# A change to a kernel

A Trainium2 kernel in Tile. Each change is traced through the code before it is run; then its result is given, and at the end why.

## The reference

~~~python
import math
import jax, jax.numpy as jnp
from jax import lax
import numpy as np
D_MODEL = 1024
BATCH = 1
SEQ = 512
DEPTH = 2
CHUNK = 64
POOL_WIDTH = D_MODEL // 2
POOL_WINDOWS = (2, 4, 8, 16)
N_POOL_GROUPS = len(POOL_WINDOWS)
POOL_GROUP = POOL_WIDTH // N_POOL_GROUPS
ATTN_WIDTH = D_MODEL - POOL_WIDTH
HEAD_DIM = 64
N_HEADS = ATTN_WIDTH // HEAD_DIM
ROPE_DIM = HEAD_DIM // 4
ROPE_THETA = 500000.0
IDX_HEADS = 8
IDX_DIM = 64
IDX_ROPE_DIM = IDX_DIM // 4
TOPK_MAX = 256
Q_BLOCK = 64
D_FF = 4 * D_MODEL
EPS = 1e-6
SPLITS = (POOL_WIDTH, ATTN_WIDTH, ATTN_WIDTH, ATTN_WIDTH, IDX_HEADS * IDX_DIM, IDX_DIM, IDX_HEADS)
IN_WIDTH = sum(SPLITS)
SPLIT_POINTS = tuple(int(v) for v in np.cumsum(SPLITS)[:-1])
kernel_name = "hymba_pool_dsa_sandwich_trunk"
def rms_norm(x, g):
    xf = x.astype(jnp.float32)
    y = xf * lax.rsqrt(jnp.mean(xf * xf, axis=-1, keepdims=True) + EPS)
    return (y * g.astype(jnp.float32)).astype(x.dtype)
def rope_partial(x, pos, rot_dim):
    half = rot_dim // 2
    inv = ROPE_THETA ** (-jnp.arange(half, dtype=jnp.float32) / half)
    ang = pos.astype(jnp.float32)[..., None] * inv
    cos = jnp.cos(ang)[:, :, None, :]
    sin = jnp.sin(ang)[:, :, None, :]
    x1 = x[..., :half].astype(jnp.float32)
    x2 = x[..., half:rot_dim].astype(jnp.float32)
    rot = jnp.concatenate([x1 * cos - x2 * sin, x2 * cos + x1 * sin], axis=-1)
    return jnp.concatenate([rot.astype(x.dtype), x[..., rot_dim:]], axis=-1)
def pool_mixer(u, w_pool, pool_scale):
    B, S, _ = u.shape
    ug = u.reshape(B, S, N_POOL_GROUPS, POOL_GROUP)
    cs = jnp.cumsum(ug.astype(jnp.float32), axis=1)
    t = jnp.arange(S)
    outs = []
    for g, w in enumerate(POOL_WINDOWS):
        c = cs[:, :, g]
        lagged = jnp.pad(c, ((0, 0), (w, 0), (0, 0)))[:, :S]
        cnt = jnp.minimum(t + 1, w).astype(jnp.float32)[None, :, None]
        outs.append((c - lagged) / cnt - ug[:, :, g].astype(jnp.float32))
    d = jnp.stack(outs, axis=2).astype(u.dtype)
    y = jnp.einsum('bsgc,gcd->bsgd', d, w_pool)
    return y.reshape(B, S, POOL_WIDTH) * pool_scale
def dsa_attention(q, k, v, iq, ik, iw, topk):
    B, S = q.shape[0], q.shape[1]
    n_blocks = S // Q_BLOCK
    key_chunk = jnp.arange(S) // CHUNK
    ik32 = ik.astype(jnp.float32)
    def block(i):
        start = i * Q_BLOCK
        qb = lax.dynamic_slice_in_dim(q, start, Q_BLOCK, axis=1)
        iqb = lax.dynamic_slice_in_dim(iq, start, Q_BLOCK, axis=1).astype(jnp.float32)
        iwb = lax.dynamic_slice_in_dim(iw, start, Q_BLOCK, axis=1).astype(jnp.float32)
        q_chunk = (start + jnp.arange(Q_BLOCK)) // CHUNK
        allowed = key_chunk[None, :] <= q_chunk[:, None]
        logits = jnp.einsum('bqhd,bsd->bqhs', iqb, ik32) * (IDX_DIM ** -0.5)
        score = jnp.einsum('bqh,bqhs->bqs', iwb, jax.nn.relu(logits))
        score = jnp.where(allowed[None], score, -jnp.inf)
        top_val, top_idx = lax.top_k(score, topk)
        valid = jnp.isfinite(top_val)
        kg = jax.vmap(lambda kk, idx: kk[idx])(k, top_idx)
        vg = jax.vmap(lambda vv, idx: vv[idx])(v, top_idx)
        s = jnp.einsum('bqhd,bqkhd->bqhk', qb.astype(jnp.float32), kg.astype(jnp.float32)) * (HEAD_DIM ** -0.5)
        s = jnp.where(valid[:, :, None, :], s, -jnp.inf)
        p = jax.nn.softmax(s, axis=-1)
        o = jnp.einsum('bqhk,bqkhd->bqhd', p, vg.astype(jnp.float32))
        return o.astype(q.dtype)
    out = lax.map(block, jnp.arange(n_blocks))
    return jnp.transpose(out, (1, 0, 2, 3, 4)).reshape(B, S, N_HEADS * HEAD_DIM)
def setup_inputs(seed: int = 0) -> dict:
    key = jax.random.key(seed)
    ks = jax.random.split(key, 12)
    f32 = jnp.float32
    def gain(k):
        return 1.0 + 0.02 * jax.random.normal(k, (DEPTH, D_MODEL), f32)
    x = jax.random.normal(ks[0], (BATCH, SEQ, D_MODEL), f32)
    positions = jnp.broadcast_to(jnp.arange(SEQ, dtype=jnp.int32)[None, :], (BATCH, SEQ)).astype(jnp.int32)
    return {
        "x": x,
        "positions": positions,
        "g_pre_mix": gain(ks[1]),
        "w_in": jax.random.normal(ks[2], (DEPTH, D_MODEL, IN_WIDTH), f32) * D_MODEL ** -0.5,
        "w_pool": jax.random.normal(ks[3], (DEPTH, N_POOL_GROUPS, POOL_GROUP, POOL_GROUP), f32) * POOL_GROUP ** -0.5,
        "pool_scale": 1.0 + 0.02 * jax.random.normal(ks[4], (DEPTH, POOL_WIDTH), f32),
        "w_out": jax.random.normal(ks[5], (DEPTH, D_MODEL, D_MODEL), f32) * D_MODEL ** -0.5,
        "g_post_mix": gain(ks[6]),
        "g_pre_ffn": gain(ks[7]),
        "w_ff1": jax.random.normal(ks[8], (DEPTH, D_MODEL, D_FF), f32) * D_MODEL ** -0.5,
        "w_ff2": jax.random.normal(ks[9], (DEPTH, D_FF, D_MODEL), f32) * D_FF ** -0.5,
        "g_post_ffn": gain(ks[10]),
    }
def reference(x, positions, g_pre_mix, w_in, w_pool, pool_scale, w_out, g_post_mix,
              g_pre_ffn, w_ff1, w_ff2, g_post_ffn):
    B, S, _ = x.shape
    topk = min(TOPK_MAX, S // 4)
    for l in range(DEPTH):
        h = rms_norm(x, g_pre_mix[l])
        proj = h @ w_in[l]
        u_pool, q, k, v, iq, ik, iw = jnp.split(proj, SPLIT_POINTS, axis=-1)
        q = rope_partial(q.reshape(B, S, N_HEADS, HEAD_DIM), positions, ROPE_DIM)
        k = rope_partial(k.reshape(B, S, N_HEADS, HEAD_DIM), positions, ROPE_DIM)
        v = v.reshape(B, S, N_HEADS, HEAD_DIM)
        iq = rope_partial(iq.reshape(B, S, IDX_HEADS, IDX_DIM), positions, IDX_ROPE_DIM)
        ik = rope_partial(ik[:, :, None, :], positions, IDX_ROPE_DIM)[:, :, 0, :]
        iw = iw * (IDX_HEADS ** -0.5)
        a_out = pool_mixer(u_pool, w_pool[l], pool_scale[l])
        b_out = dsa_attention(q, k, v, iq, ik, iw, topk)
        mix = jnp.concatenate([a_out, b_out], axis=-1) @ w_out[l]
        x = x + rms_norm(mix, g_post_mix[l])
        h = rms_norm(x, g_pre_ffn[l])
        f = jnp.square(jax.nn.relu(h @ w_ff1[l])) @ w_ff2[l]
        x = x + rms_norm(f, g_post_ffn[l])
    return x
_drawn_inputs = setup_inputs
def setup_inputs(seed=0):
    import zlib
    import numpy as np
    out = dict(_drawn_inputs(seed))
    spreads = {}
    factors = {'pool_scale': 9.402,
     'g_pre_ffn': 2.922,
     'g_post_ffn': 9.391,
     'g_pre_mix': 2.849,
     'g_post_mix': 3.01}
    for name, (base, spread) in spreads.items():
        noise = np.random.default_rng([zlib.crc32(name.encode()), seed]).standard_normal(out[name].shape)
        drawn = base * np.exp(spread * noise) if base else spread * noise
        out[name] = __import__('jax').numpy.asarray(drawn.astype(out[name].dtype))
    for name, factor in factors.items():
        out[name] = (out[name] * factor).astype(out[name].dtype)
    return out
~~~

## The kernel

This version passes the check below. Parts that the changes do not touch are left out, as marked.

~~~python
import math
from contextlib import ExitStack
import numpy as np
import concourse.bass as bass
import concourse.tile as tile
from concourse import mybir
from concourse.masks import make_identity
from concourse._compat import with_exitstack
F32 = mybir.dt.float32
F32R = mybir.dt.float32r
I32 = mybir.dt.int32
AF = mybir.ActivationFunctionType
OP = mybir.AluOpType
P = 128
S = 512
NT = S // P
D = 1024
KC = D // P
# ... lines 19 to 26 left out
WINDOWS = (2, 4, 8, 16)
IDX_W = 584
WMAX = 584
# ... lines 30 to 35 stand in the diff
def mod_2pi_pieces(value, bits, count):
    out, rest = [], value
    for _ in range(count):
        if rest == 0.0:
            out.append(0.0)
            continue
        e = math.floor(math.log2(abs(rest))) - bits + 1
        piece = round(rest / 2.0 ** e) * 2.0 ** e
        out.append(piece)
        rest -= piece
    return out
def two_pi_exact():
    from fractions import Fraction
    return 2 * Fraction(314159265358979323846264338327950288419716939937510, 10 ** 50)
def centred_pieces(power, bits, count):
    from fractions import Fraction
    tp = two_pi_exact()
    if power is None:
        rest = tp
    else:
        v = Fraction(2 ** power)
        rest = v - round(v / tp) * tp
    out = []
    for _ in range(count):
        f = abs(float(rest))
        e = math.floor(math.log2(f)) - bits + 1
        unit = Fraction(2) ** e
        piece = round(rest / unit) * unit
# ... lines 64 to 72 stand in the diff
        self.n_load = self.n_split = 0
        self.raw = {}
        self.split_engine = lambda i: "pool"
    def add(self, src, r0, nrows, c0, ncols):
        ids = []
        for r in range(r0, r0 + nrows, 2 * P):
            k = len(self.loads)
            n = min(2, (r0 + nrows - r) // P)
            self.loads.append((src, r, n, c0, ncols))
            for j in range(n):
                ids.append(len(self.chunks))
                self.chunks.append((k, j, ncols))
        return ids
    def start(self):
        for _ in range(NRAW):
            self._load()
        for _ in range(NWS):
            self._split()
    def _load(self):
        if self.n_load >= len(self.loads):
            return
        src, r, n, c0, ncols = self.loads[self.n_load]
# ... lines 95 to 108 stand in the diff
        raw = self.raw[k][:, j, :n]
# ... lines 110 to 117 stand in the diff
    def get(self, i):
        assert i < self.n_split, (i, self.n_split)
        return self.tiles[i]
    def done(self):
        self._split()
@with_exitstack
# ... lines 124 to 144 stand in the diff
        return t4p.tile([P, 1024], F32R, name=name, tag="t4")
# ... lines 146 to 161 stand in the diff
        p["idx"] = ws.add(w_in[l], 0, D, OFF_I, IDX_W)
        p["k"] = ws.add(w_in[l], 0, D, OFF_K, 512)
# ... lines 164 to 175 stand in the diff
                p["ff1", b] = ws.add(w_ff1[l], 0, D, 512 * b, 512)
            for hf in range(2):
                p["ff2", g, hf] = ws.add(w_ff2[l], 1024 * g, 1024, 512 * hf, 512)
        plan.append(p)
    gains = {}
# ... lines 181 to 187 stand in the diff
    identf = cst.tile([P, P], F32, name="identf")
    make_identity(nc, identf)
    ident = cst.tile([P, P], F32R, name="ident")
    dve.tensor_copy(ident, identf)
    neg_half = cst.tile([P, 1], F32, name="neg_half")
    pool.memset(neg_half, -0.5)
    recip = cst.tile([P, 16], F32, name="recip")
# ... lines 195 to 208 stand in the diff
        invt = cst.tile([P, 1, 8], F32, name="invt")
        for j in range(8):
            pool.memset(invt[:, 0, j:j + 1], float(inv[j]))
        shp = [P, NT, 8]
        buf = t4p.tile([P, 8, NT, 8], F32, name="ropebuf", tag="t4")
        ang, m1, m2, nn, tv, a2, a3, a4 = [buf[:, i] for i in range(8)]
        dve.tensor_tensor(ang, posf.to_broadcast(shp), invt.to_broadcast(shp), op=OP.mult)
        def nearest(dst, src, e):
            magic = 1.5 * 2.0 ** (23 + e)
            dve.tensor_scalar(dst, src, magic, None, op0=OP.add)
            dve.tensor_scalar(dst, dst, magic, None, op0=OP.subtract)
        def madd(acc, src, c):
            dve.scalar_tensor_tensor(acc, src, c, acc, op0=OP.mult, op1=OP.add)
        nearest(m1, ang, 21)
        dve.tensor_tensor(tv, ang, m1, op=OP.subtract)
        nearest(m2, tv, 11)
        dve.tensor_tensor(tv, tv, m2, op=OP.subtract)
        dve.tensor_scalar(m1, m1, 2.0 ** -21, None, op0=OP.mult)
        dve.tensor_scalar(m2, m2, 2.0 ** -11, None, op0=OP.mult)
# ... lines 228 to 243 left out
        for hf in range(2):
# ... lines 245 to 257 left out
    def pre_norm(t, gain):
# ... lines 259 to 262 left out
        rs = rstd_of([ss])
        for hf in range(2):
            c = slice(512 * hf, 512 * hf + 512)
            dve.scalar_tensor_tensor(h[:, c], xs[t][:, c], rs, gain[:, c], op0=OP.mult, op1=OP.mult)
            ps = pm("hT")
# ... lines 268 to 270 left out
            hi = A[:, 0, 4 * hf:4 * hf + 4, t * P:(t + 1) * P]
# ... lines 272 to 274 left out
    def post_norm(t, halves, gain):
        big = t8("pn").bitcast(F32)
        ss = small(2, "ss2")
        for hf in range(2):
            act.activation(big[:, 512 * hf:512 * hf + 512], halves[hf], AF.Square,
                           accum_out=ss[:, hf:hf + 1])
        rs = rstd_of([ss[:, 0:1], ss[:, 1:2]])
        for hf in range(2):
# ... lines 283 to 286 left out
    def mm3(ps, lhs, rhs, first, last):
        for i, (a, b) in enumerate(PASSES):
            pe.matmul(ps, lhs(a), rhs(b), start=first and i == 0, stop=last and i == 2)
    def tok(t):
        return slice(t * P, (t + 1) * P)
# ... lines 292 to 299 left out
    def heads_stacked(dst_hl, row, heads):
        r = row.rearrange("p (h o d) -> p h o d", o=1, d=HD)
        act.activation(dst_hl[:, :, 0:1], r, AF.Copy)
        dve.tensor_tensor(dst_hl[:, :, 1:2], r, dst_hl[:, :, 0:1].bitcast(F32), op=OP.subtract)
    def heads_doubled(dst, row, heads):
        r = row.rearrange("p (h o d) -> p h o d", o=1, d=HD).to_broadcast([P, heads, 2, HD])
        act.activation(dst[:, 0], r, AF.Copy)
        dve.tensor_tensor(dst[:, 1], r, dst[:, 0].bitcast(F32), op=OP.subtract)
    def transposed(dst, srcs, eng):
        ps = pm("tr", F32R)
        n = len(srcs)
        for j, s_ in enumerate(srcs):
            pe.transpose(ps[:, j * P:(j + 1) * P], s_, ident)
        pv = ps[:, :n * P].rearrange("p (a b) -> p a b", a=n)
        if eng == "act":
            act.activation(dst, pv, AF.Copy)
        else:
            dve.tensor_copy(dst, pv)
    def fl(ap):
        return ap.rearrange("p a b -> p (a b)")
    for t in range(NT):
        pre_norm(t, gains["pre_mix", 0])
    for l in range(DEPTH):
# ... lines 323 to 332 stand in the diff
        work, iqS = {}, {}
        score = {}
        for t in range(NT):
            n = P * (t + 1)
            banks = [psg.tile([P, 512], F32, name="pi", tag="pg")[:, :292] for _ in range(2)]
            for kc in range(KC):
                w = ws.get(p["idx"][kc])
                for hf in range(2):
                    mm3(banks[hf], lambda a: A[:, a, kc, tok(t)],
                        lambda b: w[:, b, 292 * hf:292 * hf + 292], kc == 0, kc == KC - 1)
                if t == NT - 1:
                    ws.done()
            row = t2("irow")
            act.activation(row[:, 0:292], banks[0], AF.Copy)
            act.activation(row[:, 292:576], banks[1][:, 0:284], AF.Copy)
            iw = small(8, "iw")
            act.activation(iw, banks[1][:, 284:292], AF.Copy, scale=float(np.float32(8 ** -0.5)))
            rope(row[:, :576], t, 9)
            hl = t4("ihl")
            hs = hl[:, :].rearrange("p (h a d) -> p h a d", h=8, a=2)
            heads_stacked(hs, row[:, 0:512], 8)
            ikh = t4("ikh")[:, 0:256].rearrange("p (a h o d) -> p a h o d", a=2, h=1, o=2)
            heads_doubled(ikh, row[:, 512:576], 1)
            iq = t4("iqS").rearrange("p (h n) -> p h n", h=8)
            for g in range(2):
                transposed(iq[:, 4 * g:4 * g + 4], [hl[:, (4 * g + j) * P:(4 * g + j + 1) * P] for j in range(4)],
                           "act" if g else "dve")
            transposed(ikD[:, :, tok(t)], [ikh[:, a].rearrange("p h o d -> p (h o d)") for a in range(2)], "act")
# ... lines 361 to 367 stand in the diff
                act.activation(r, ps, AF.Relu, scale=0.125)
                if h == 0:
                    dve.tensor_scalar(acc, r, iw[:, 0:1], 0.0, op0=OP.mult, op1=OP.add)
                else:
                    dve.scalar_tensor_tensor(acc, r, iw[:, h:h + 1], acc, op0=OP.mult, op1=OP.add)
            pool.memset(acc[0:64, n - 64:n], NOT_ALLOWED)
        bias = {}
        def select(t):
            n = P * (t + 1)
            acc = score[t]
            b = wkp.tile([P, n], F32, name=f"bias{t}", tag=f"bias{t}")
            bias[t] = b
            if n > TOPK:
                m8 = small(8, "m8")
                for i in range(TOPK // 8):
                    src = acc if i == 0 else b
                    dve.max(m8, src)
                    dve.match_replace(b, m8, src, REPLACED)
                dve.tensor_scalar(b, b, 2.0 * NOT_ALLOWED, None, op0=OP.is_le)
            else:
                dve.tensor_scalar(b, acc, 0.9 * NOT_ALLOWED, None, op0=OP.is_gt)
            dve.scalar_tensor_tensor(b, acc, 0.0, b, op0=OP.mult, op1=OP.is_lt)
            dve.tensor_scalar(b, b, 1.0, MASKED, op0=OP.subtract, op1=OP.mult)
        def rows_block(ids, evac):
            banks = [pg() for _ in range(NT)]
            for kc in range(KC):
                w = ws.get(ids[kc])
                for t in range(NT):
                    mm3(banks[t], lambda a: A[:, a, kc, tok(t)], lambda b: w[:, b, :512],
                        kc == 0, kc == KC - 1)
                ws.done()
            for t in range(NT):
                evac(t, banks[t])
        def evac_k(t, ps):
            row = t2("krow")[:, :512]
            act.activation(row, ps, AF.Copy)
            rope(row, t, H)
            hl = t4("khl")
            heads_stacked(hl.rearrange("p (h a d) -> p h a d", h=8, a=2), row, 8)
            for g in range(2):
                transposed(kS[:, 4 * g:4 * g + 4, tok(t)],
                           [hl[:, (4 * g + j) * P:(4 * g + j + 1) * P] for j in range(4)],
                           "act" if g else "dve")
        def evac_q(t, ps):
# ... lines 412 to 419 stand in the diff
        def evac_v(t, ps):
# ... lines 421 to 474 stand in the diff
                    st = small(4, "st")
                    dve.tensor_tensor_reduce(s, ps, bias[t], 1.0, -3.0e38, OP.add, OP.max, st[:, 0:1])
                    dve.tensor_scalar(st[:, 1:2], st[:, 0:1], -0.125, None, op0=OP.mult)
                    act.activation(s, s, AF.Exp, scale=0.125, bias=st[:, 1:2], accum_out=st[:, 2:3])
                    dve.reciprocal(st[:, 3:4], st[:, 2:3])
                    dve.tensor_scalar(s, s, st[:, 3:4], None, op0=OP.mult)
                    pt = pm("pt")
                    for c in range(nk):
                        pe.transpose(pt[:, c * P:(c + 1) * P], s[:, c * P:(c + 1) * P], identf)
# ... lines 484 to 523 stand in the diff
        facc = None
        for g in range(4):
# ... lines 526 to 553 stand in the diff
                        w = ws.get(ids[kc])
                        for j in range(4):
                            mm3(banks[j], lambda a: w[:, a, j * P:(j + 1) * P], lambda b: A[:, b, kc, :],
                                kc == 0, kc == KC - 1)
                        ws.done()
                    for j in range(4):
                        evac_f(j, banks[j], slice(0, S))
            if facc is None:
                facc = c0p.tile([P, NT, D], F32, name="facc", tag="c0")
            for hf in range(2):
                ids = p["ff2", g, hf]
                cs = slice(512 * hf, 512 * hf + 512)
                banks = [pg() for _ in range(NT)]
                last = g == 3 and hf == 1
# ... lines 568 to 574 stand in the diff
                    ws.done()
                if last:
                    for t in range(NT):
                        for c in range(4, KC):
                            step(c, t)
                            if t == NT - 1:
                                ws.done()
                for t in range(NT):
                    if g == 0:
                        act.activation(facc[:, t, cs], banks[t], AF.Copy)
                    else:
                        dve.tensor_tensor(facc[:, t, cs], banks[t], facc[:, t, cs], op=OP.add)
        for t in range(NT):
            post_norm(t, [facc[:, t, 0:512], facc[:, t, 512:1024]], gains["post_ffn", l])
# ... lines 589 to 595 stand in the diff
    import concourse.bacc as bacc
    from concourse.bass_utils import run_bass_kernel_spmd
    nc = bacc.Bacc("TRN2", target_bir_lowering=False, num_devices=1, dynamic_dma_scratch_size=1024)
    arrays, args = {}, []
    for name in _INS:
        a = np.ascontiguousarray(inputs[name])
        arrays[f"in_{name}_dram"] = a
        args.append(nc.dram_tensor(f"in_{name}_dram", a.shape, mybir.dt.from_np(a.dtype),
                                   kind="ExternalInput").ap())
    args.append(nc.dram_tensor("out_0_dram", (1, S, D), F32, kind="ExternalOutput").ap())
    with tile.TileContext(nc) as tc:
        hymba_trunk(tc, *args)
    r = run_bass_kernel_spmd(nc, [arrays], core_ids=[0])
    return r.results[0]["out_0_dram"]
~~~

## The check

Each version is built for the chip and then run in the instruction-level simulator with its race detector on. The run must end, and the outputs must be finite and agree with the reference within bounds. A version can fail by a data race, a semaphore race, a deadlock, NaN or inf, wrong values, a read of memory that it has not written, or a refusal by the build. The simulator fills memory that was never written with NaN and refuses most reads of bytes that still belong to an earlier tile. Tile gives a tile its slot at its first write; tiles of one tag take their slots in the order in which the code first writes them, while other ready work may be reordered; a deadlock over slots is found when the kernel is built.

## Change 1, to the kernel above

~~~diff
--- before.py
+++ after.py
@@ -30,6 +30,7 @@
 OFF_POOL, OFF_Q, OFF_K, OFF_V, OFF_I = 0, 512, 1024, 1536, 2048
 NWS = 8
 NRAW = 2
+OUT_ORDER = (0, 1, 2, 3, 4, 5, 6, 7)
 REPLACED = -3.0e38
 NOT_ALLOWED = -1.0e38
 MASKED = 1.0e30
@@ -64,9 +65,189 @@
         out.append(float(piece))
         rest -= piece
     return out
+class Planner:
+    LATENCY = {("pe", "pe"): 0, ("pe", "act"): 197, ("pe", "dve"): 197,
+               ("act", "act"): 34, ("act", "dve"): 152, ("act", "pe"): 377, ("act", "pool"): 170,
+               ("dve", "dve"): 127, ("dve", "act"): 128, ("dve", "pe"): 362, ("dve", "pool"): 203,
+               ("pool", "pool"): 102, ("pool", "dve"): 74, ("pool", "act"): 100, ("pool", "pe"): 309}
+    DMA_LANDS = 1600
+    CELL = 64
+    def __init__(self, nc):
+        self.nc = nc
+        self.ops = []
+        self.writer, self.readers = {}, {}
+        self.rings, self.before, self.first = {}, {}, {}
+        self.touched = {}
+    def engine(self, name, real):
+        return _Recorder(self, name, real)
+    def new_tile(self, ring, bufs, ap):
+        tiles = self.rings.setdefault(ring, [])
+        name = ap.tensor.name
+        self.before[name] = (tiles[-bufs] if len(tiles) >= bufs else None, tiles[-1] if tiles else None)
+        self.touched[name] = []
+        tiles.append(name)
+    def cells(self, ap):
+        name = ap.tensor.name
+        if name not in self.touched:
+            return None, ()
+        dims = list(ap.ap)
+        step = dims[0][0]
+        start, off = divmod(ap.offset, step) if step else (0, ap.offset)
+        rows = dims[0][1]
+        halves = (0, 1) if rows > 64 else ((1,) if start >= 64 else (0,))
+        offs = [off]
+        for st, n in dims[1:-1]:
+            offs = [o + st * i for o in offs for i in (range(n) if st else (0,))]
+        st, n = dims[-1] if len(dims) > 1 else (1, 1)
+        width = 1 + abs(st) * (n - 1)
+        out = set()
+        for o in offs:
+            for c in range(o // self.CELL, (o + width - 1) // self.CELL + 1):
+                for h in halves:
+                    out.add((name, c, h))
+        return name, out
+    def record(self, engine, cost, fn, writes, reads):
+        i = len(self.ops)
+        deps, soft = set(), set()
+        names = set()
+        for ap in list(writes) + list(reads):
+            name, _ = self.cells(ap)
+            if name is None or name in names:
+                continue
+            names.add(name)
+            if not self.touched[name]:
+                old, prev = self.before[name]
+                if old is not None:
+                    deps.update(self.touched[old])
+                    self.touched[old] = None
+                if prev is not None and self.touched[prev]:
+                    soft.add(self.touched[prev][0])
+            else:
+                soft.add(self.touched[name][0])
+            self.touched[name].append(i)
+        for ap in reads:
+            for c in self.cells(ap)[1]:
+                if c in self.writer:
+                    deps.add(self.writer[c])
+                self.readers.setdefault(c, []).append(i)
+        for ap in writes:
+            for c in self.cells(ap)[1]:
+                if c in self.writer:
+                    deps.add(self.writer[c])
+                deps.update(self.readers.get(c, ()))
+                self.writer[c] = i
+                self.readers[c] = []
+        deps.discard(i)
+        self.ops.append((engine, cost, fn, deps, soft - deps))
+    def lag(self, a, b):
+        ea, eb = self.ops[a][0], self.ops[b][0]
+        if ea == "sp":
+            return self.DMA_LANDS
+        return self.LATENCY.get((ea, eb), 150)
+    def issue(self):
+        import heapq
+        ops = self.ops
+        n = len(ops)
+        succ = [[] for _ in range(n)]
+        missing = [0] * n
+        for i, (_, _, _, deps, soft) in enumerate(ops):
+            for d in deps:
+                succ[d].append((i, True))
+            for d in soft:
+                succ[d].append((i, False))
+            missing[i] = len(deps) + len(soft)
+        rank = [0.0] * n
+        for i in range(n - 1, -1, -1):
+            tail = 0.0
+            for j, hard in succ[i]:
+                tail = max(tail, rank[j] + (self.lag(i, j) if hard else -ops[i][1]))
+            rank[i] = ops[i][1] + tail
+        ready = [0.0] * n
+        free, waiting, able = {}, {}, {}
+        for e in {o[0] for o in ops}:
+            free[e], waiting[e], able[e] = 0.0, [], []
+        for i in range(n):
+            if not missing[i]:
+                heapq.heappush(waiting[ops[i][0]], (0.0, i))
+        left = n
+        while left:
+            best = None
+            for e in free:
+                if able[e]:
+                    t = free[e]
+                elif waiting[e]:
+                    t = max(free[e], waiting[e][0][0])
+                else:
+                    continue
+                if best is None or t < best[0]:
+                    best = (t, e)
+            t, e = best
+            while waiting[e] and waiting[e][0][0] <= t:
+                _, i = heapq.heappop(waiting[e])
+                heapq.heappush(able[e], (self.key(i, rank), i))
+            _, i = heapq.heappop(able[e])
+            end = t + ops[i][1]
+            free[e] = end
+            ops[i][2]()
+            left -= 1
+            for j, hard in succ[i]:
+                ready[j] = max(ready[j], end + self.lag(i, j) if hard else t)
+                missing[j] -= 1
+                if not missing[j]:
+                    heapq.heappush(waiting[ops[j][0]], (ready[j], j))
+        self.planned = max(free.values())
+    def key(self, i, rank):
+        return -rank[i]
+class _Ring:
+    def __init__(self, planner, pool, bufs):
+        self.planner, self.pool, self.bufs = planner, pool, bufs
+    def tile(self, shape, dtype, name, tag=None):
+        ap = self.pool.tile(shape, dtype, name=name, tag=tag or name)
+        self.planner.new_tile((id(self.pool), tag or name), self.bufs, ap)
+        return ap
+class _Recorder:
+    def __init__(self, planner, name, real):
+        self.planner, self.name, self.real = planner, name, real
+    def __getattr__(self, method):
+        def call(*args, **kw):
+            out = kw["out"] if "out" in kw else args[0]
+            writes = [out] + ([kw["accum_out"]] if kw.get("accum_out") is not None else [])
+            if method == "tensor_tensor_reduce":
+                writes.append(args[7])
+            reads = [a for k, a in list(enumerate(args))[1:] + list(kw.items())
+                     if isinstance(a, bass.AP) and k not in ("out", "accum_out") and all(a is not w for w in writes)]
+            self.planner.record(self.name, self.cost(method, args, kw, out, reads),
+                                lambda: getattr(self.real, method)(*args, **kw), writes, reads)
+        return call
+    def cost(self, method, args, kw, out, reads):
+        def free(ap):
+            return math.prod(c for _, c in list(ap.ap)[1:])
+        def psum(ap):
+            return ap.space == bass.MemoryType.PSUM
+        n = free(out)
+        scalars = sum(free(a) == 1 and n > 1 for a in reads)
+        if self.name == "pe":
+            if method == "transpose":
+                return 56 if args[1].dtype == F32R else 109
+            return max(n / 2.4 + 2.5, 107 if free(args[1]) > 64 else 56)
+        if self.name == "act":
+            accum = kw.get("accum_out") is not None
+            return (53 if any(psum(a) for a in reads[:1]) else 93) + n / 1.2 + 93 * (accum + scalars)
+        if self.name == "dve":
+            if method in ("max", "match_replace"):
+                return 70 + 1.04 * free(args[-1] if method == "max" else args[2])
+            fast = method in ("tensor_copy", "tensor_scalar") and not any(psum(a) for a in [out] + reads)
+            return 70 + (0.52 if fast else 1.04) * n + 60 * scalars
+        if self.name == "pool":
+            if method == "memset":
+                return 50
+            return (70 + 1.2 * n) if method == "tensor_scalar" else (464 if n == 1 else 50 + 2.3 * n)
+        nbytes = math.prod(c for _, c in out.ap) * 4
+        return max(450.0, nbytes / 360.0)
 class WeightStream:
-    def __init__(self, nc, raw_pool, ws_pool):
-        self.nc, self.raw_pool, self.ws_pool = nc, raw_pool, ws_pool
+    def __init__(self, engines, raw_pool, ws_pool):
+        self.act, self.dve, self.pool, self.sp = engines
+        self.raw_pool, self.ws_pool = raw_pool, ws_pool
         self.loads = []
         self.chunks = []
         self.tiles = []
@@ -95,14 +276,13 @@
         t = self.raw_pool.tile([P, 2, WMAX], F32, name="wraw")
         self.raw[self.n_load] = t
         self.n_load += 1
-        self.nc.sync.dma_start(
+        self.sp.dma_start(
             t[:, :n, :ncols],
             src[r:r + n * P, c0:c0 + ncols].rearrange("(c p) n -> p c n", p=P))
     def _split(self):
         i = self.n_split
         if i >= len(self.chunks):
             return
-        nc = self.nc
         k, j, n = self.chunks[i]
         while k >= self.n_load:
             self._load()
@@ -110,8 +290,8 @@
         w = self.ws_pool.tile([P, 2, WMAX], F32R, name="ws")
         self.tiles.append(w)
         self.n_split += 1
-        nc.scalar.activation(w[:, 0, :n], raw, AF.Copy)
-        eng = nc.vector if self.split_engine(i) == "dve" else nc.gpsimd
+        self.act.activation(w[:, 0, :n], raw, AF.Copy)
+        eng = self.dve if self.split_engine(i) == "dve" else self.pool
         eng.tensor_tensor(w[:, 1, :n], raw, w[:, 0, :n].bitcast(F32), op=OP.subtract)
         if j == self.loads[k][2] - 1:
             self._load()
@@ -124,21 +304,31 @@
 def hymba_trunk(ctx: ExitStack, tc: tile.TileContext, x, positions, g_pre_mix, w_in, w_pool,
                 pool_scale, w_out, g_post_mix, g_pre_ffn, w_ff1, w_ff2, g_post_ffn, out):
     nc = tc.nc
-    pe, act, dve, pool = nc.tensor, nc.scalar, nc.vector, nc.gpsimd
-    cst = ctx.enter_context(tc.tile_pool(name="cst", bufs=1))
-    c0p = ctx.enter_context(tc.tile_pool(name="c0p", bufs=1))
-    c1p = ctx.enter_context(tc.tile_pool(name="c1p", bufs=1))
-    c2p = ctx.enter_context(tc.tile_pool(name="c2p", bufs=1))
-    gp = ctx.enter_context(tc.tile_pool(name="gp", bufs=2))
-    rawp = ctx.enter_context(tc.tile_pool(name="rawp", bufs=NRAW))
-    wsp = ctx.enter_context(tc.tile_pool(name="wsp", bufs=NWS))
-    t8p = ctx.enter_context(tc.tile_pool(name="t8p", bufs=2))
-    t4p = ctx.enter_context(tc.tile_pool(name="t4p", bufs=4))
-    t2p = ctx.enter_context(tc.tile_pool(name="t2p", bufs=6))
-    wkp = ctx.enter_context(tc.tile_pool(name="wkp", bufs=1))
-    tiny = ctx.enter_context(tc.tile_pool(name="tiny", bufs=8))
-    psg = ctx.enter_context(tc.tile_pool(name="psg", bufs=4, space=bass.MemoryType.PSUM))
-    psm = ctx.enter_context(tc.tile_pool(name="psm", bufs=4, space=bass.MemoryType.PSUM))
+    planner = Planner(nc)
+    pe, act, dve, pool, sp = [planner.engine(n, e) for n, e in (
+        ("pe", nc.tensor), ("act", nc.scalar), ("dve", nc.vector), ("pool", nc.gpsimd), ("sp", nc.sync))]
+    ctx.enter_context(tc.manual_schedule())
+    ctx.enter_context(nc.allow_non_contiguous_dma("rows of four bytes: positions and scales"))
+    def ring(name, bufs, space=bass.MemoryType.SB):
+        return _Ring(planner, ctx.enter_context(tc.tile_pool(name=name, bufs=bufs, space=space)), bufs)
+    cst = ring("cst", 1)
+    c0p = ring("c0p", 1)
+    c1p = ring("c1p", 1)
+    c2a = ring("c2a", 1)
+    c2b = ring("c2b", 1)
+    gp = ring("gp", 2)
+    rawp = ring("rawp", NRAW)
+    wsp = ring("wsp", NWS)
+    t8p = ring("t8p", 2)
+    t4p = ring("t4p", 4)
+    mxp = ring("mxp", 1)
+    t2p = ring("t2p", 6)
+    wkp = ring("wkp", 1)
+    tiny = ring("tiny", 4)
+    psg = ring("psg", 4, space=bass.MemoryType.PSUM)
+    psm = ring("psm", 2, space=bass.MemoryType.PSUM)
+    pss = ring("pss", 1, space=bass.MemoryType.PSUM)
+    pso = ring("pso", 1, space=bass.MemoryType.PSUM)
     def t8(name):
         return t8p.tile([P, 2048], F32R, name=name, tag="t8")
     def t4(name):
@@ -146,16 +336,18 @@
     def t2(name):
         return t2p.tile([P, WMAX], F32, name=name, tag="t2")
     def small(n, name):
-        return tiny.tile([P, 8], F32, name=name, tag="tiny")[:, :n]
+        return tiny.tile([P, 8], F32, name=name, tag=name)[:, :n]
     def pg(name="pg"):
         return psg.tile([P, 512], F32, name=name, tag="pg")
     def pm(name="pm", dt=F32):
         return psm.tile([P, 512], dt, name=name, tag="pm")
+    def pq(i, name="pq"):
+        return (pso if i % 2 else pss).tile([P, 512], F32, name=name, tag="po" if i % 2 else "pq")
     xs = [cst.tile([P, D], F32, name=f"x{t}") for t in range(NT)]
     for t in range(NT):
-        nc.sync.dma_start(xs[t], x[0, t * P:(t + 1) * P, :])
+        sp.dma_start(xs[t], x[0, t * P:(t + 1) * P, :])
     A = cst.tile([P, 2, KC, S], F32R, name="A")
-    ws = WeightStream(nc, rawp, wsp)
+    ws = WeightStream((act, dve, pool, sp), rawp, wsp)
     plan = []
     for l in range(DEPTH):
         p = {}
@@ -164,12 +356,12 @@
         p["q"] = ws.add(w_in[l], 0, D, OFF_Q, 512)
         p["v"] = ws.add(w_in[l], 0, D, OFF_V, 512)
         p["pool"] = ws.add(w_in[l], 0, D, OFF_POOL, 512)
-        for pair in range(2):
+        for pair in (1, 0):
             ids = []
-            for r in range(0, D, 2 * P):
-                a = ws.add(w_out[l], r, 2 * P, 0, 512)
-                b = ws.add(w_out[l], r, 2 * P, 512, 512)
-                ids += [(a[0], b[0]), (a[1], b[1])]
+            for kc in OUT_ORDER[::2]:
+                a = ws.add(w_out[l], kc * P, 2 * P, 0, 512)
+                b = ws.add(w_out[l], kc * P, 2 * P, 512, 512)
+                ids += [(kc, a[0], b[0]), (kc + 1, a[1], b[1])]
             p["out", pair] = ids
         for g in range(4):
             for b in (2 * g, 2 * g + 1):
@@ -181,7 +373,7 @@
     def load_gain(key, src, l):
         gt = gp.tile([P, D], F32, name="gain", tag="gain")
         row = src[l:l + 1, :]
-        nc.sync.dma_start(gt, row.to_broadcast([P, D]))
+        sp.dma_start(gt, row.to_broadcast([P, D]))
         gains[key] = gt
     load_gain(("pre_mix", 0), g_pre_mix, 0)
     ws.start()
@@ -195,14 +387,12 @@
     for t in range(16):
         pool.memset(recip[:, t:t + 1], 1.0 / (t + 1))
     pscale = cst.tile([P, DEPTH, 4], F32, name="pscale")
-    with nc.allow_non_contiguous_dma("per-channel scales"):
-        nc.sync.dma_start(pscale, pool_scale.rearrange("l (g p) -> p l g", p=P))
+    sp.dma_start(pscale, pool_scale.rearrange("l (g p) -> p l g", p=P))
     cosT = cst.tile([P, NT, 16], F32, name="cosT")
     sinT = cst.tile([P, NT, 16], F32, name="sinT")
     def rope_tables():
         posi = cst.tile([P, NT], I32, name="posi")
-        with nc.allow_non_contiguous_dma("positions"):
-            nc.sync.dma_start(posi, positions.rearrange("o (t p) -> p (o t)", p=P))
+        sp.dma_start(posi, positions.rearrange("o (t p) -> p (o t)", p=P))
         posf = cst.tile([P, NT, 1], F32, name="posf")
         dve.tensor_copy(posf.rearrange("p t o -> p (t o)"), posi)
         inv = (np.float64(ROPE_THETA) ** (-np.arange(8) / 8.0)).astype(np.float32)
@@ -323,10 +513,10 @@
         p = plan[l]
         kS = c0p.tile([P, H, S], F32R, name="kS", tag="c0")
         ikD = c1p.tile([P, 2, S], F32R, name="ikD", tag="c1")
-        qrow = c2p.tile([P, NT, 512], F32, name="qrow", tag="c2")
+        qrow = c2a.tile([P, NT, 512], F32, name="qrow", tag="c2a")
         wp = cst.tile([P, 2, 4, P], F32R, name=f"wp{l}", tag="wp")
         wpr = t2("wpr")[:, :512]
-        nc.sync.dma_start(wpr.rearrange("p (g n) -> p g n", g=4), w_pool[l].rearrange("g p n -> p g n"))
+        sp.dma_start(wpr.rearrange("p (g n) -> p g n", g=4), w_pool[l].rearrange("g p n -> p g n"))
         act.activation(wp[:, 0], wpr.rearrange("p (g n) -> p g n", g=4), AF.Copy)
         pool.tensor_tensor(wp[:, 1], wpr.rearrange("p (g n) -> p g n", g=4), wp[:, 0].bitcast(F32),
                            op=OP.subtract)
@@ -361,7 +551,7 @@
             acc = wkp.tile([P, n], F32, name=f"sc{t}", tag=f"sc{t}")
             score[t] = acc
             for h in range(H):
-                ps = pm("lg")[:, :n]
+                ps = pq(h, "lg")[:, :n]
                 for a in range(2):
                     pe.matmul(ps, iq[:, h], ikD[:, a, :n], start=a == 0, stop=a == 1)
                 r = t2("relu")[:, :n]
@@ -412,8 +602,7 @@
             act.activation(qrow[:, t], ps, AF.Copy)
             rope(qrow[:, t], t, H)
         rows_block(p["k"], evac_k)
-        select(0)
-        select(1)
+        select(3)
         rows_block(p["q"], evac_q)
         select(2)
         vS = c1p.tile([P, 2, NT, 512], F32R, name="vS", tag="c1")
@@ -421,54 +610,29 @@
             act.activation(vS[:, 0, t], ps, AF.Copy)
             dve.tensor_tensor(vS[:, 1, t], ps, vS[:, 0, t].bitcast(F32), op=OP.subtract)
         rows_block(p["v"], evac_v)
-        select(3)
-        banks = [pg() for _ in range(4)]
-        for kc in range(KC):
-            w = ws.get(p["pool"][kc])
-            for g in range(4):
-                mm3(banks[g], lambda a: w[:, a, g * P:(g + 1) * P], lambda b: A[:, b, kc, :],
-                    kc == 0, kc == KC - 1)
-            ws.done()
-        for g in range(4):
-            win = WINDOWS[g]
-            u = t2("u")
-            pool.memset(u[:, 0:16], 0.0)
-            act.activation(u[:, 16:528], banks[g], AF.Copy)
-            cur, lag = u, 1
-            while lag < win:
-                lo = 16 - (win - 2 * lag)
-                nxt = t2("win")
-                pool.tensor_tensor(nxt[:, lo:528], cur[:, lo:528], cur[:, lo - lag:528 - lag], op=OP.add)
-                cur, lag = nxt, 2 * lag
-            d = t2("d")
-            dve.scalar_tensor_tensor(d[:, 0:512], cur[:, 16:528], 1.0 / win, u[:, 16:528],
-                                     op0=OP.mult, op1=OP.subtract)
-            e = small(8, "edge") if win <= 8 else t2("edge")
-            dve.tensor_tensor(e[:, :win - 1], cur[:, 16:16 + win - 1], recip[:, :win - 1], op=OP.mult)
-            dve.tensor_tensor(d[:, 0:win - 1], e[:, :win - 1], u[:, 16:16 + win - 1], op=OP.subtract)
-            dh = t4("dh").rearrange("p (a n) -> p a n", a=2)
-            act.activation(dh[:, 0], d[:, 0:512], AF.Copy)
-            pool.tensor_tensor(dh[:, 1], d[:, 0:512], dh[:, 0].bitcast(F32), op=OP.subtract)
-            ps = pm("mix")
-            mm3(ps, lambda a: wp[:, a, g, :], lambda b: dh[:, b, :], True, True)
-            sc = pscale[:, l, g:g + 1]
-            act.activation(A[:, 0, g, :], ps, AF.Copy, scale=sc)
-            dve.scalar_tensor_tensor(A[:, 1, g, :], ps, sc, A[:, 0, g, :].bitcast(F32),
-                                     op0=OP.mult, op1=OP.subtract)
+        select(1)
+        select(0)
+        early = c2b.tile([P, 2, 4, 2 * P], F32R, name="early", tag="c2b")
+        def mixed(a, c, t, rows=slice(0, P)):
+            if c >= 4 and t >= 2:
+                return early[rows, a, c - 4, tok(t - 2)]
+            return A[rows, a, c, tok(t)]
         def attention(t):
             nk = t + 1
             n = P * nk
-            qd = t8("qd").rearrange("p (a h n) -> p a h n", a=2, h=8)
-            heads_doubled(qd.rearrange("p a h (o d) -> p a h o d", o=2), qrow[:, t], 8)
-            qT = [t4("qT").rearrange("p (a h n) -> p a h n", a=2, h=4) for _ in range(2)]
+            qT = []
             for g in range(2):
+                qd = t4("qd").rearrange("p (a h n) -> p a h n", a=2, h=4)
+                heads_doubled(qd.rearrange("p a h (o d) -> p a h o d", o=2),
+                              qrow[:, t, 256 * g:256 * g + 256], 4)
+                qT.append(t4("qT").rearrange("p (a h n) -> p a h n", a=2, h=4))
                 for a in range(2):
-                    transposed(qT[g][:, a], [qd[:, a, 4 * g + j] for j in range(4)], "act" if a else "dve")
+                    transposed(qT[g][:, a], [qd[:, a, j] for j in range(4)], "act" if a else "dve")
             for hp in range(4):
                 pT = t8("pT").rearrange("p (a c b n) -> p a c b n", a=2, c=4, b=2)
                 for b in range(2):
                     h = 2 * hp + b
-                    ps = pm("s")[:, :n]
+                    ps = pq(0, "s")[:, :n]
                     for a in range(2):
                         pe.matmul(ps, qT[h // 4][:, a, h % 4], kS[:, h, :n], start=a == 0, stop=a == 1)
                     s = t2("s")[:, :n]
@@ -484,40 +648,79 @@
                     pv = pt[:, :n].rearrange("p (c n) -> p c n", c=nk)
                     act.activation(pT[:, 0, :nk, b], pv, AF.Copy)
                     dve.tensor_tensor(pT[:, 1, :nk, b], pv, pT[:, 0, :nk, b].bitcast(F32), op=OP.subtract)
-                po = pm("po")[:, :256]
+                po = pq(1, "po")[:, :256]
                 for c in range(nk):
                     mm3(po, lambda a: vS[:, a, c, hp * P:(hp + 1) * P], lambda b: fl(pT[:, b, c]),
                         c == 0, c == nk - 1)
                 for b in range(2):
                     rs = slice(64 * b, 64 * b + 64)
                     src = po[rs, b * P:(b + 1) * P]
-                    hi = A[rs, 0, 4 + hp, tok(t)]
+                    hi = mixed(0, 4 + hp, t, rs)
                     act.activation(hi, src, AF.Copy)
-                    dve.tensor_tensor(A[rs, 1, 4 + hp, tok(t)], src, hi.bitcast(F32), op=OP.subtract)
+                    dve.tensor_tensor(mixed(1, 4 + hp, t, rs), src, hi.bitcast(F32), op=OP.subtract)
+        mix_engine = dve
+        def pooling_mixer():
+            for g in range(4):
+                win = WINDOWS[g]
+                bank = pg("pool")
+                for kc in range(KC):
+                    w = ws.get(p["pool"][kc])
+                    mm3(bank, lambda a: w[:, a, g * P:(g + 1) * P], lambda b: A[:, b, kc, :],
+                        kc == 0, kc == KC - 1)
+                    if g == 3:
+                        ws.done()
+                mx = mxp.tile([P, 3, 544], F32, name="mx", tag="mx")
+                u, spare = mx[:, 0], [mx[:, 1], mx[:, 2]]
+                pool.memset(u[:, 0:16], 0.0)
+                act.activation(u[:, 16:528], bank, AF.Copy)
+                cur, lag = u, 1
+                while lag < win:
+                    lo = 16 - (win - 2 * lag)
+                    nxt = spare.pop(0)
+                    if cur is not u:
+                        spare.append(cur)
+                    mix_engine.tensor_tensor(nxt[:, lo:528], cur[:, lo:528], cur[:, lo - lag:528 - lag], op=OP.add)
+                    cur, lag = nxt, 2 * lag
+                d = spare[0]
+                dve.scalar_tensor_tensor(d[:, 0:512], cur[:, 16:528], 1.0 / win, u[:, 16:528],
+                                         op0=OP.mult, op1=OP.subtract)
+                e = u[:, 528:544]
+                dve.tensor_tensor(e[:, :win - 1], cur[:, 16:16 + win - 1], recip[:, :win - 1], op=OP.mult)
+                dve.tensor_tensor(d[:, 0:win - 1], e[:, :win - 1], u[:, 16:16 + win - 1], op=OP.subtract)
+                dh = mxp.tile([P, 2, 512], F32R, name="dh", tag="dh")
+                act.activation(dh[:, 0], d[:, 0:512], AF.Copy)
+                pool.tensor_tensor(dh[:, 1], d[:, 0:512], dh[:, 0].bitcast(F32), op=OP.subtract)
+                ps = pg("mix")
+                mm3(ps, lambda a: wp[:, a, g, :], lambda b: dh[:, b], True, True)
+                sc = pscale[:, l, g:g + 1]
+                act.activation(A[:, 0, g, :], ps, AF.Copy, scale=sc)
+                dve.scalar_tensor_tensor(A[:, 1, g, :], ps, sc, A[:, 0, g, :].bitcast(F32),
+                                         op0=OP.mult, op1=OP.subtract)
         load_gain(("post_mix", l), g_post_mix, l)
         load_gain(("pre_ffn", l), g_pre_ffn, l)
         def out_pair(pair):
             ids = p["out", pair]
             tt = (2 * pair, 2 * pair + 1)
             banks = [[pg() for _ in range(2)] for _ in tt]
-            for kc in range(KC):
+            for n, (kc, *halves) in enumerate(ids):
                 for i, t in enumerate(tt):
                     for hf in range(2):
-                        w = ws.get(ids[kc][hf])
-                        mm3(banks[i][hf], lambda a: A[:, a, kc, tok(t)], lambda b: w[:, b, :512],
-                            kc == 0, kc == KC - 1)
-                if kc % 2 == 1:
+                        w = ws.get(halves[hf])
+                        mm3(banks[i][hf], lambda a: mixed(a, kc, t), lambda b: w[:, b, :512],
+                            n == 0, n == KC - 1)
+                if n % 2 == 1:
                     for _ in range(4):
                         ws.done()
             for i, t in enumerate(tt):
                 post_norm(t, banks[i], gains["post_mix", l])
                 pre_norm(t, gains["pre_ffn", l])
+        attention(3)
+        pooling_mixer()
+        attention(2)
+        attention(1)
         attention(0)
-        attention(1)
+        out_pair(1)
         out_pair(0)
-        attention(2)
-        attention(3)
-        out_pair(1)
         load_gain(("post_ffn", l), g_post_ffn, l)
         if l + 1 < DEPTH:
             load_gain(("pre_mix", l + 1), g_pre_mix, l + 1)
@@ -526,28 +729,31 @@
             f1 = []
             for bi in range(2):
                 blk = 2 * g + bi
-                f = (c1p if bi == 0 else c2p).tile([P, 2, 4, S], F32R, name="f1", tag="c1" if bi == 0 else "c2")
+                if bi == 0:
+                    f = [c2a.tile([P, 4, S], F32R, name="f1h", tag="c2a"), c2b.tile([P, 4, S], F32R, name="f1l", tag="c2b")]
+                else:
+                    f = c1p.tile([P, 2, 4, S], F32R, name="f1", tag="c1")
+                    f = [f[:, 0], f[:, 1]]
                 f1.append(f)
                 ids = p["ff1", blk]
                 def evac_f(j, ps, cols):
                     r = t2("fr")[:, :ps.shape[1]]
                     act.activation(r, ps, AF.Relu)
                     dve.tensor_tensor(r, r, r, op=OP.mult)
-                    act.activation(f[:, 0, j, cols], r, AF.Copy)
-                    pool.tensor_tensor(f[:, 1, j, cols], r, f[:, 0, j, cols].bitcast(F32), op=OP.subtract)
+                    act.activation(f[0][:, j, cols], r, AF.Copy)
+                    pool.tensor_tensor(f[1][:, j, cols], r, f[0][:, j, cols].bitcast(F32), op=OP.subtract)
                 if blk == 0:
-                    for tp in range(2):
+                    for tp in (1, 0):
                         cols = slice(256 * tp, 256 * tp + 256)
-                        banks = [pm("pf") for _ in range(4)]
-                        for kc in range(KC):
-                            w = ws.get(ids[kc])
-                            for j in range(4):
-                                mm3(banks[j][:, :256], lambda a: w[:, a, j * P:(j + 1) * P],
+                        for j in range(4):
+                            bank = pq(j, "pf")[:, :256]
+                            for kc in range(KC):
+                                w = ws.get(ids[kc])
+                                mm3(bank, lambda a: w[:, a, j * P:(j + 1) * P],
                                     lambda b: A[:, b, kc, cols], kc == 0, kc == KC - 1)
-                            if tp == 1:
-                                ws.done()
-                        for j in range(4):
-                            evac_f(j, banks[j][:, :256], cols)
+                                if tp == 0 and j == 3:
+                                    ws.done()
+                            evac_f(j, bank, cols)
                 else:
                     banks = [pg() for _ in range(4)]
                     for kc in range(KC):
@@ -568,7 +774,7 @@
                 def step(c, t):
                     w = ws.get(ids[c])
                     f = f1[c // 4]
-                    mm3(banks[t], lambda a: f[:, a, c % 4, tok(t)], lambda b: w[:, b, :512], c == 0, c == KC - 1)
+                    mm3(banks[t], lambda a: f[a][:, c % 4, tok(t)], lambda b: w[:, b, :512], c == 0, c == KC - 1)
                 for c in range(4 if last else KC):
                     for t in range(NT):
                         step(c, t)
@@ -589,7 +795,8 @@
             if l + 1 < DEPTH:
                 pre_norm(t, gains["pre_mix", l + 1])
             else:
-                nc.sync.dma_start(out[0, tok(t), :], xs[t])
+                sp.dma_start(out[0, tok(t), :], xs[t])
+    planner.issue()
 _INS = ["x", "positions", "g_pre_mix", "w_in", "w_pool", "pool_scale", "w_out", "g_post_mix",
         "g_pre_ffn", "w_ff1", "w_ff2", "g_post_ffn"]
 def kernel(**inputs):
~~~

### Trace

1. The hunks in order.
 - `OUT_ORDER`: a constant giving chunk order for `w_out`.
 - `Planner`, `_Ring`, `_Recorder`: every engine call is recorded, given dependencies per 64-element cell and partition half, then issued in planned order. `new_tile` records slot rotation per tag.
 - `WeightStream`: takes recorder engines; tags `wraw` and `ws` are unchanged.
 - Pools: `c2p` becomes `c2a` and `c2b`; `mxp` is new; `tiny` has one tag per name with 4 bufs. PSUM is `psg` 4, `psm` 2, `pss` 1, `pso` 1. `pq(i)` selects a single-bank pool.
 - Plan: pair 1 of `w_out` comes before pair 0, with triples `(kc, a, b)`.
 - DMAs go through `sp`; `qrow` moves to `c2a`; logits use `pq(h)`.
 - Selects run 3, 2, 1, 0. `early` in `c2b` holds attention output for t >= 2.
 - `attention` has one `qd` per group of four heads, with scores in `pss` and `po` in `pso`.
 - The pooling code becomes `pooling_mixer`, with the group loop outermost, called between `attention(3)` and `attention(2)`.
 - `out_pair` reads through `mixed`. `f1` is split into high and low parts, and block 0 uses one `pq` bank per j.
 - `planner.issue()` ends the trace.

2. Does `issue` keep recorded read-after-write order? A reader adds `self.writer[c]` to `deps`; a writer adds the last writer and all readers. `issue` runs `ops[i][2]()` and only then decrements `missing[j]`. An op is therefore emitted after all its deps, and the emitted list is a topological order of the recorded program. An in-place operand that is the same object is dropped from `reads`, but its write still takes the previous writer. `tensor_tensor_reduce` adds `args[7]`, which is `st[:, 0:1]`. Recorded semantics are preserved.

3. Can a partition-half or cell computation lose an overlap? `po[rs, ...]` has 64 rows starting at 0 or 64, giving half 0 or 1; 128 rows give both. Middle dimensions are enumerated, and the last has width `1 + abs(st) * (n - 1)`. F32 and F32R are both 4 bytes, so bitcasts keep offsets. No overlap is lost.

4. `make_identity(nc, identf)` is not recorded. It is traced before `planner.issue()`, so `identf` is written ahead of every reader.

5. Slots. A first touch depends on all touches of `tiles[-bufs]` and softly on the first touch of the previous tile. In `t4`, one attention creates qd, qT, qd, qT: exactly four. `qT[0]` serves hp 0 and 1, `qT[1]` serves hp 2 and 3, and the next `t4` tile comes in the following attention. The mixer in between takes `mx` and `dh` from `mxp` and no `t4` tile. In `c1`, ikD ends with the scores, vS ends at `attention(0)`, and f1 follows. In `c2a`, qrow ends at `attention(0)` and `f1h` follows. In `c2b`, `early` ends at `out_pair(1)`. No tile is touched after its replacement.

6. PSUM: 4 + 2 + 1 + 1 = 8 banks, all of them. `out_pair` takes 4 of `psg`; the mixer takes `pool` and `mix` in turn.

7. SBUF, in bytes per partition. xs 16384, A 32768, c0, c1 and c2a+c2b 49152, gains 8192, raw 9344, ws 37376, t8 16384, t4 16384, t2 14016, scores and biases 10240: 210240. Printed small constants: identf and ident 1024, wp 4096, cos and sin 512, others about 224, giving about 216096. `mxp` is 3·544·4 = 6528 plus 4096, giving 226720. The limit is 229376 less the 1024 of scratch, or about 223 KiB. Each `tiny` tag costs 128, so about 12 tags fit; five names are printed (`ss`, `ss2`, `iw`, `m8`, `st`). `rstd_of` and any tiles in it are left out, so the total cannot be closed exactly, but nothing printed exceeds it.

8. Weights. For pooling, `ws.get(p["pool"][kc])` runs for g = 0..3, and `ws.done()` only `if g == 3`. Eight chunks are held against NWS = 8, all split beforehand, so the assertion holds. Block 0 of ff1 likewise releases at `tp == 0 and j == 3`. For `w_out`, each of the four double steps consumes a0, a1, b0, b1 and calls `done` four times. The plan puts pair 1 first and the code calls `out_pair(1)` first, so they agree.

9. Window buffers, win = 16. The passes write mx1 [2:528], mx2 [4:528], mx1 [8:528], mx2 [16:528], reading from 1, 2, 4 and 8 upward. Each start was written before (`u[:, 0:16]` by memset). `d = spare[0]` is mx1, free by then. For win = 2, cur is mx1 and d is mx2. `e = u[:, 528:544]` needs at most 15 columns. These are sound.

10. What does `A` hold while the mixer runs? It holds h transposed, chunks 0..7. The removed code filled four banks over all kc and only afterwards evacuated each group, so every read of `A` preceded every write. Now, inside `for g in range(4)`:
 - `mm3(bank, lambda a: w[:, a, g * P:(g + 1) * P], lambda b: A[:, b, kc, :], kc == 0, kc == KC - 1)` for kc 0..7;
 - later in the same trip, `act.activation(A[:, 0, g, :], ps, AF.Copy, scale=sc)` and the DVE write of `A[:, 1, g, :]`.

11. By hand. g = 0 reads chunks 0..7 of h, correctly, then overwrites chunk 0 with pool output. g = 1 at kc = 0 reads `A[:, b, 0, :]`, which is now group 0's output, scaled by pool_scale near 9.4; chunks 1..7 are still h. It then overwrites chunk 1. g = 3 reads chunks 0, 1 and 2 as mixed output and only 3..7 as h. Does anything redirect these writes? `mixed` is not used in the mixer, and `early` covers only c >= 4. Does the planner undo it? By step 2 the g = 1 matmul has g = 0's write as a dep, so the wrong read is enforced on every schedule.

12. The effect: groups 1..3 project with one to three of eight 128-row blocks replaced by unrelated data. The values stay finite, since those bytes are written. They feed `w_out` and the residual in both layers, far beyond rounding.

13. Remaining places. `attention(3)` and `attention(2)` write `early`, so they do not disturb `A`. `attention(1)` and `attention(0)` write chunks 4..7 of tokens 0..255 after the mixer. `out_pair(1)` rewrites `A` tokens 256..511 through `pre_norm`, and `out_pair(0)` reads tokens 0..255, which are disjoint. The split `f1` indexing `f[a][:, c % 4, tok(t)]` matches both forms.

14. Weighing. Ordering, slots, banks and weight streaming close on printed lines, and the space total stays slightly open because of unseen tiles. The overwrite of chunk g before later groups read it is certain on every schedule and raises no error. The forecast is a run that completes with finite but wrong output.

Verdict before the run: it gives wrong values (chance of passing: 3 in 100).

### Result

The version gave wrong values.

~~~text
output 0 (1, 512, 1024): relative error 1.232e+00 (under 2e-2 is asked for); farthest at (0, 126, 1011): -64.7393798828125 for 14.360569953918457
~~~

## Trying a fix

Steps 10 and 11 found it: the relative error 1.232e+00, and -64.74 for 14.36 at (0, 126, 1011), fit groups 1 to 3 projecting from overwritten chunks of `A`. The repair records all four projections before any write of `A`; `psg` has the four banks.

~~~diff
--- before.py
+++ after.py
@@ -661,7 +661,8 @@
         mix_engine = dve
         def pooling_mixer():
+            banks = []
             for g in range(4):
-                win = WINDOWS[g]
                 bank = pg("pool")
+                banks.append(bank)
                 for kc in range(KC):
                     w = ws.get(p["pool"][kc])
@@ -670,8 +671,10 @@
                     if g == 3:
                         ws.done()
+            for g in range(4):
+                win = WINDOWS[g]
                 mx = mxp.tile([P, 3, 544], F32, name="mx", tag="mx")
                 u, spare = mx[:, 0], [mx[:, 1], mx[:, 2]]
                 pool.memset(u[:, 0:16], 0.0)
-                act.activation(u[:, 16:528], bank, AF.Copy)
+                act.activation(u[:, 16:528], banks[g], AF.Copy)
                 cur, lag = u, 1
                 while lag < win:
~~~

Every projection read of `A` is now recorded before the first mixer write, so the planner makes those writes wait. The new risk is in `psg`: four `pool` tiles fill it, and in the planner's ring each `mix` tile waits for the `pool` tile of the same group, already copied into `u` by then. SBUF and weight releases stay as they were. A second numerical fault hidden behind the first remains possible, but the other printed reads and writes of `A` are in order. Chance of passing: 90 in 100.

The patched version passed the check.

The run confirms that the repair passes; the patched version was not run on a chip. It cures the fault: every projection read of `A` is recorded before the mixer's first write, so each write waits for the reads of the cells that it replaces, which is an order that the data needs. The projections keep groups outermost, and the four `pool` tiles now take the four `psg` banks. The `kc`-outermost loop before the change is another form.

## Why change 1 failed

The part of a buffer that is overwritten in place must have had the last read of its old values, and dependency tracking does not supply that: between calls that conflict over a cell, `record` keeps the order in which the code makes them. The rule comes from the code. Before the change, the four-bank loop over `kc` protected the same writes to `A`. A chip would read the same replaced chunks, since the order is fixed by the program (not run there).

The trace in hindsight. The forecast was right, and by the real cause. Steps 10 and 11 decided it.

Step 7 is false in one count: "five names are printed (`ss`, `ss2`, `iw`, `m8`, `st`)". The printed `small` calls name four, `ss2`, `iw`, `m8` and `st`; the naming of `ss` would lie in left-out lines. Recounted, its 226720 bytes hold. The failing version built and ran to an output, which settles the doubt over space. The patched version passed with no further edit, so no second fault showed.

To carry over. When a loop nest is turned so that groups become outermost, check whether a group's result is written over values that later groups still have to read; correct dependency tracking only enforces the wrong order.
